# A change to a kernel

A Trainium2 kernel in Tile. Each change is traced through the code before it is run; then its result is given, and at the end why.

## The inputs

From the reference program:

~~~python
D_MODEL = 1024
BATCH = 1
SEQ = 256
DEPTH = 2
GRID_W = 64
CTX_LEN = 256
N_MOD = 9
RMS_EPS = 1e-6
GN_EPS = 1e-6
D_FF = 2816
NA_HEADS = 8
NA_HEAD_DIM = 64
NA_WIDTH = NA_HEADS * NA_HEAD_DIM
WIN_R = 8
WIN_C = 16
HY_WIDTH = D_MODEL - NA_WIDTH
HY_BANDS = 8
HY_EMB = 1 + 2 * HY_BANDS
HY_ORDER = 64
HY_TARGET = 1e-2
HY_FAST_PCT = 0.3
HY_SLOW_PCT = 1.5
EVEN_IN = 3 * NA_WIDTH + 3 * HY_WIDTH
EVEN_CAT = NA_WIDTH + HY_WIDTH
RET_HEADS = 4
RET_KEY_DIM = D_MODEL // RET_HEADS
RET_VAL_DIM = 2 * RET_KEY_DIM
RET_QK = RET_HEADS * RET_KEY_DIM
RET_V = RET_HEADS * RET_VAL_DIM
RET_IN = 2 * RET_QK + 2 * RET_V
RET_CHUNK = 128
ROPE_BASE = 10000.0
kernel_name = "hybrid_na_hyena_retention_dit"
~~~

The reference program's inputs, by name, type and shape:

~~~text
x: float32 [1, 256, 1024]
c: float32 [1, 1024]
ctx: float32 [1, 256, 1024]
c_ctx: float32 [1024]
w_mod: float32 [2, 1024, 9216]
b_mod: float32 [2, 9216]
norm_gain: float32 [2, 3, 1024]
ffn_a_in: float32 [2, 1024, 5632]
ffn_a_out: float32 [2, 2816, 1024]
ffn_b_in: float32 [2, 1024, 5632]
ffn_b_out: float32 [2, 2816, 1024]
even_in: float32 [1, 1024, 3072]
even_out: float32 [1, 1024, 1024]
na_q_gain: float32 [1, 64]
na_k_gain: float32 [1, 64]
na_rpb: float32 [1, 8, 15, 31]
hy_conv_w: float32 [1, 3, 1536]
hy_conv_b: float32 [1, 1536]
hy_fw1: float32 [1, 17, 64]
hy_fb1: float32 [1, 64]
hy_fw2: float32 [1, 64, 64]
hy_fb2: float32 [1, 64]
hy_fw3: float32 [1, 64, 64]
hy_fb3: float32 [1, 64]
hy_fw4: float32 [1, 64, 1024]
hy_freq: float32 [1, 64]
hy_bias: float32 [1, 512]
ret_in: float32 [1, 1024, 6144]
ret_out: float32 [1, 2048, 1024]
ret_logit_f: float32 [1, 4]
ret_logit_b: float32 [1, 4]
~~~

## The kernel

This version passes the check below. Parts that the changes do not touch are left out, as marked.

~~~python
import math
from contextlib import ExitStack
import numpy as np
import concourse.bass as bass
import concourse.tile as tile
from concourse import mybir
F32 = mybir.dt.float32
F32R = mybir.dt.float32r
BF16 = mybir.dt.bfloat16
AF = mybir.ActivationFunctionType
ALU = mybir.AluOpType
AX = mybir.AxisListType
P = 128
D = 1024
KB = D // P
L = 256
TOK = 2 * L
DFF = 2816
NJ = DFF // P
NH = NJ // 2
EPS = 1e-6
MAGIC = 12582912.0
LOG_SET = "natural_log_exp_and_others"
WSLOT = NH * P
C_GAIN = 0
C_BMOD = C_GAIN + 48
C_C2 = C_BMOD + 144
C_CONV = C_C2 + 16
C_QKG = C_CONV + 48
# ... lines 30 to 35 left out
C_ID = C_LOGIT + 8
C_ONE = C_ID + P
C_BLK = C_ONE + P
C_N = C_BLK + P
def _mod_order():
    return [(0, i) for i in range(2, 9)] + [(1, i) for i in range(9)]
# ... lines 42 to 56 stand in the diff
    def page(shape=None, dt=F32, name="page"):
        tag = free.pop(0)
        low[0] = min(low[0], len(free))
        t = pagep.tile(shape or [P, TOK], dt, tag=tag, name=name)
        held[id(t)] = (tag, t)
        return t
    def drop(*ts):
        for t in ts:
            free.append(held.pop(id(t))[0])
    def ps(shape=None, name="ps"):
        return psp.tile(shape or [P, 512], F32, tag="ps", name=name)
    def act(out, in_, func, **k):
        S.activation(out=out, in_=in_, func=func, **k)
    def f(ap):
        return ap.bitcast(F32)
    cst = one.tile([P, C_N], F32, name="cst")
    ident = cst[:, C_ID:C_ID + P]
    ones = cst[:, C_ONE:C_ONE + P]
    blk = cst[:, C_BLK:C_BLK + P]
    epst = one.tile([P, 1], F32, name="epst")
    scb = one.tile([P, 2, D], F32, name="scb")
    junk = one.tile([P, D], BF16, name="junk")
    MOD = [one.tile([P, 9, KB, 2], F32, name=f"mod{l}") for l in range(2)]
    gst = [one.tile([P, KB, 2], F32, name=f"gs{i}") for i in range(2)]
# ... lines 81 to 101 left out
    def w_dma():
        i = wpos["dma"]
        if i >= len(worder):
            return
        ap, n = worder[i]
        t = wraw.tile([P, WSLOT], F32, tag="raw", name="raw")
        SY.dma_start(out=t[:, :n], in_=ap)
        raws[i] = t
        wpos["dma"] += 1
    def w_split():
# ... lines 112 to 118 left out
        hi = whl.tile([P, WSLOT], F32R, tag="hi", name="whi")
        lo = whl.tile([P, WSLOT], F32R, tag="lo", name="wlo")
        act(hi[:, :n], t[:, :n], AF.Copy)
        V.tensor_tensor(out=lo[:, :n], in0=t[:, :n], in1=f(hi[:, :n]), op=ALU.subtract)
# ... lines 123 to 129 stand in the diff
        wpos["get"] += 1
        return hls.pop(i)
    def mm3(o, w, c0, c1, x, x0, x1, start, stop):
        T.matmul(o, lhsT=w[0][:, c0:c1], rhs=x[0][:, x0:x1], start=start, stop=False)
        T.matmul(o, lhsT=w[0][:, c0:c1], rhs=x[1][:, x0:x1], start=False, stop=False)
        T.matmul(o, lhsT=w[1][:, c0:c1], rhs=x[0][:, x0:x1], start=False, stop=stop)
# ... lines 136 to 142 left out
        t = modp.tile([P, D], F32, tag="wm", name="wm")
        SY.dma_start(out=t, in_=I["wmt"][n])
        mtile[n] = t
        mpos["dma"] += 1
    def mod_step(n=1):
        for _ in range(n):
# ... lines 149 to 153 left out
            l, idx, b = mlist[i]
            t = mtile.pop(i)
            bcol = cst[:, C_BMOD + l * 72 + idx * 8 + b:C_BMOD + l * 72 + idx * 8 + b + 1]
            for s in range(1 if (l == 1 and idx >= 5) else 2):
                V.tensor_tensor_reduce(out=junk, in0=t, in1=scb[:, s, :], scale=1.0, scalar=bcol,
                                       op0=ALU.mult, op1=ALU.add,
                                       accum_out=MOD[l][:, idx, b, s:s + 1])
            mpos["get"] += 1
            m_dma()
# ... lines 163 to 168 stand in the diff
    def xs(s, m):
# ... lines 170 to 195 stand in the diff
        drop(acc[s])
        return p
    def norm_chain(s, p):
# ... lines 199 to 215 stand in the diff
        V.scalar_tensor_tensor(out=gst[n % 2][:, :, :ns], in0=MOD[l][:, 3 * n + 1, :, :ns], scalar=1.0,
                               in1=gcol(l, n).unsqueeze(2).to_broadcast([P, KB, ns]),
                               op0=ALU.add, op1=ALU.mult)
# ... lines 219 to 221 left out
        V.tensor_scalar(out=gate[:, :, :ns], in0=MOD[l][:, 3 * n + 2, :, :ns], scalar1=1.0 if n == 1 else 0.5, scalar2=None,
                        op0=ALU.mult)
    H = []
    def h_alloc():
        H.clear()
        for k in range(KB):
            H.append((page(dt=F32R, name="hhi"), page(dt=F32R, name="hlo")))
    def h_free():
        for a in H:
            drop(*a)
        H.clear()
    def hdst(s, k):
        return H[k][0][:, s * L:(s + 1) * L], H[k][1][:, s * L:(s + 1) * L]
# ... lines 235 to 240 stand in the diff
        def stream(self, s):
            p = norm_mm(s)
# ... lines 243 to 251 stand in the diff
            for k in range(lo, hi):
                wt = w[k // per]
# ... lines 254 to 321 stand in the diff
            mm3(p[:, n0:n1], w, k * P, (k + 1) * P, H[k], n0, n1, k == 0, k == KB - 1)
        return p
    def split_to(src, hi, lo):
        act(hi, src, AF.Copy)
        V.tensor_tensor(out=lo, in0=src, in1=f(hi), op=ALU.subtract)
    def ffn(l, n, norm_in, norm_out, lat_only=False):
        w = L if lat_only else TOK
        for h in range(2):
            Gt = []
            def evac(pa, pb):
                sg = page([P, w], name="sg")
                act(sg, pa[:, :w], AF.Silu)
                V.tensor_tensor(out=sg, in0=sg, in1=pb[:, :w], op=ALU.mult)
                g = (page([P, w], F32R, "ghi"), page([P, w], F32R, "glo"))
                split_to(sg, g[0], g[1])
                drop(sg)
# ... lines 338 to 344 stand in the diff
            for j in range(j0, NH):
# ... lines 346 to 352 stand in the diff
                set_gate(l, n)
# ... lines 354 to 397 stand in the diff
            if i == 0:
                T.matmul(p[:64, :L], lhsT=cst[:17, C_FW1:C_FW1 + 64], rhs=cst[:17, C_EMB:C_EMB + L],
                         start=True, stop=True)
            else:
                c0 = C_FW2 if i == 1 else C_FW3
                T.matmul(p[:64, :L], lhsT=cst[:64, c0:c0 + 64], rhs=h, start=True, stop=True)
                drop(h)
            a = page([64, L], name="fa")
            n = page([64, L], name="fn")
            V.tensor_scalar(out=a, in0=p[:64, :L], scalar1=cst[:64, C_FB + 1 + i:C_FB + 2 + i], scalar2=freq,
# ... lines 408 to 419 stand in the diff
            pf = ps(name="pff"), ps(name="pfb")
            for j in range(2):
                T.matmul(pf[j], lhsT=h[:, i * P:(i + 1) * P], rhs=fw4[j], start=True, stop=True)
            hf = page(name="hf")
            hb = page(name="hb")
            V.tensor_tensor(out=hf, in0=pf[0], in1=win[i], op=ALU.mult)
            V.tensor_tensor(out=hb, in0=pf[1], in1=win[i], op=ALU.mult)
            V.tensor_tensor(out=hs[i], in0=hf, in1=hb, op=ALU.add)
            V.tensor_tensor(out=hd[i], in0=hb, in1=hf, op=ALU.subtract)
# ... lines 429 to 436 stand in the diff
                for tb in range(2):
# ... lines 438 to 457 stand in the diff
            pv = p.rearrange("p (s t) -> p s t", s=2)
            col = [cst[:, C_CONV + i * 12 + cb:C_CONV + i * 12 + cb + 1] for i in range(4)]
            act(u.rearrange("p s t -> p (s t)"), p, AF.Identity, scale=col[1], bias=col[3])
            V.scalar_tensor_tensor(out=u[:, :, 1:], in0=pv[:, :, :L - 1], scalar=col[0], in1=u[:, :, 1:],
                                   op0=ALU.mult, op1=ALU.add)
# ... lines 463 to 505 stand in the diff
            rsqrt(y, pss, 1.0 / 64, TOK)
# ... lines 507 to 579 stand in the diff
            q, k = qk[0][b], qk[1][b]
            bias = page([P, 2, 256], name="bias")
            SY.dma_start(out=bias, in_=I["rpb"][h])
# ... lines 583 to 613 left out
        def attend(h, prs, prc, po):
            r = slice(64 * (h % 2), 64 * (h % 2) + 64)
            pt = [page([P, 2, 256], name="pt") for _ in range(2)]
            for qb in range(2):
# ... lines 618 to 620 left out
                for i in range(2):
                    dst = pt[i][:, :, qb * P:(qb + 1) * P]
# ... lines 623 to 632 left out
            for kb in range(4):
                T.matmul(po[r, :L], lhsT=vt[kb][:, h * 64:(h + 1) * 64], rhs=pt[kb // 2][:, kb % 2, :],
                         start=kb == 0, stop=kb == 3)
            for kb in range(2):
# ... lines 637 to 661 stand in the diff
        xl = cst[:, C_LOGIT:C_LOGIT + 8]
        V.tensor_scalar(out=t8[0], in0=xl, scalar1=-1.0, scalar2=None, op0=ALU.mult)
        V.tensor_tensor(out=t8[0], in0=xl, in1=t8[0], op=ALU.max)
        act(t8[1], t8[0], AF.Exp, scale=-1.0)
        V.tensor_scalar(out=t8[0], in0=t8[1], scalar1=2.0, scalar2=None, op0=ALU.add)
        V.reciprocal(out=t8[0], in_=t8[0])
        V.tensor_tensor(out=t8[1], in0=t8[1], in1=t8[0], op=ALU.mult)
        V.tensor_tensor(out=t8[2], in0=t8[1], in1=t8[1], op=ALU.mult)
# ... lines 670 to 673 left out
        V.tensor_tensor(out=t8[0], in0=t8[0], in1=t8[1], op=ALU.mult)
        V.tensor_scalar(out=t8[3], in0=xl, scalar1=-1.0, scalar2=0.0, op0=ALU.mult, op1=ALU.max)
        V.scalar_tensor_tensor(out=t8[0], in0=t8[0], scalar=2.0, in1=t8[3], op0=ALU.mult, op1=ALU.add)
        V.tensor_scalar(out=lg, in0=t8[0], scalar1=-1.0, scalar2=None, op0=ALU.mult)
        lg256 = one.tile([P, 8], F32, name="lg256")
        V.tensor_scalar(out=lg256, in0=lg, scalar1=256.0, scalar2=None, op0=ALU.mult)
        nlg = t8[0]
        rope = page([P, 2, 256], name="rope")
        SY.dma_start(out=rope, in_=I["rope"])
# ... lines 683 to 715 left out
        def decay(h):
            lf, lb = lg[:, h:h + 1], lg[:, 4 + h:5 + h]
            dl, dc, t = page(name="dl"), page(name="dc"), page(name="dt")
# ... lines 719 to 728 left out
        V.tensor_scalar(out=nlg, in0=lg, scalar1=-1.0, scalar2=None, op0=ALU.mult)
        nlb = nlg[:, 4:8]
        def tok_proj(ntb, po, w, kh):
            for tb in range(ntb):
                for k4 in range(4):
                    k = kh * 4 + k4
                    hs_ = slice(tb * P, (tb + 1) * P)
                    ws_ = slice(k4 * 256, (k4 + 1) * 256)
                    T.matmul(po[tb], lhsT=H[k][0][:, hs_], rhs=w[0][:, ws_], start=k == 0, stop=False)
# ... lines 738 to 746 stand in the diff
                for kb in range(2):
                    tb = 2 * i + kb
# ... lines 749 to 751 left out
                dd = (dl, dc)[i]
                V.scalar_tensor_tensor(out=dd, in0=p.rearrange("p a b -> p (a b)"), scalar=1.0 / 16, in1=dd,
                                       op0=ALU.mult, op1=ALU.mult)
# ... lines 755 to 822 stand in the diff
    z = {}
    def featT(x):
        return x.T.reshape(4, 2, P, L).transpose(0, 2, 1, 3).reshape(4, P, 2 * L)
# ... lines 826 to 829 left out
    cst = np.zeros((P, C_N), f4)
# ... lines 831 to 835 left out
    cst[:, C_QKG] = np.tile(g["na_q_gain"][0], 2)
    cst[:, C_QKG + 1] = np.tile(g["na_k_gain"][0], 2)
# ... lines 838 to 849 left out
    cst[:, C_LOGIT + 4:C_LOGIT + 8] = g["ret_logit_b"][0]
    cst[:, C_ID:C_ID + P] = np.eye(P)
    cst[:, C_ONE:C_ONE + P] = 1.0
# ... lines 853 to 859 stand in the diff
        return w.reshape(K // P, P, C // P, P).transpose(2, 1, 0, 3).reshape(C // P, P, K)
    ffi, ffo = [], []
    for l in range(2):
        for nm in "ab":
# ... lines 864 to 869 left out
    def tok_tiles(w):
        C = w.shape[1]
# ... lines 872 to 881 stand in the diff
    wq, wk = wr[:, :1024][:, perm], wr[:, 1024:2048][:, perm]
    vt, gt = tok_tiles(wr[:, 2048:4096]), tok_tiles(wr[:, 4096:6144])
# ... lines 884 to 892 left out
    fwd = [np.cos(ph), np.sin(ph)]
    inv = [np.cos(ph).T / 256, -np.sin(ph).T / 256]
# ... lines 895 to 899 left out
    dc = c[None, :] - c[:, None] + 15
# ... lines 901 to 926 left out
~~~

## The check

Each version is built for the chip and then run in the instruction-level simulator with its race detector on. The run must end, and the outputs must be finite and agree with the reference within bounds. A version can fail by a data race, a semaphore race, a deadlock, NaN or inf, wrong values, a read of memory that it has not written, or a refusal by the build. The simulator fills memory that was never written with NaN and refuses most reads of bytes that still belong to an earlier tile. Tile gives a tile its slot at its first write; tiles of one tag take their slots in the order in which the code first writes them, while other ready work may be reordered; a deadlock over slots is found when the kernel is built.

## Change 1, to the kernel above

~~~diff
--- before.py
+++ after.py
@@ -42,15 +42,16 @@
 def body(ctx, tc, I, out):
     nc = tc.nc
     V, S, T, SY, G = nc.vector, nc.scalar, nc.tensor, nc.sync, nc.gpsimd
-    wraw = ctx.enter_context(tc.tile_pool(name="wraw", bufs=4))
+    wraw = ctx.enter_context(tc.tile_pool(name="wraw", bufs=3))
     whl = ctx.enter_context(tc.tile_pool(name="whl", bufs=4))
     modp = ctx.enter_context(tc.tile_pool(name="modp", bufs=2))
     one = ctx.enter_context(tc.tile_pool(name="one", bufs=1))
     pagep = ctx.enter_context(tc.tile_pool(name="pagep", bufs=1))
     sml = ctx.enter_context(tc.tile_pool(name="sml", bufs=6))
-    psp = ctx.enter_context(tc.tile_pool(name="psp", bufs=8, space=bass.MemoryType.PSUM))
+    psp = ctx.enter_context(tc.tile_pool(name="psp", bufs=7, space=bass.MemoryType.PSUM))
+    pso = ctx.enter_context(tc.tile_pool(name="pso", bufs=1, space=bass.MemoryType.PSUM))
     ctx.enter_context(tc.manual_schedule())
-    NPAGE = 57
+    NPAGE = 60
     free = [f"pg{i}" for i in range(NPAGE)]
     held = {}
     low = [NPAGE]
@@ -123,7 +124,7 @@
         hls[i] = (hi, lo)
         wpos["split"] += 1
         w_dma()
-    def w_get(ahead=2):
+    def w_get(ahead=3):
         i = wpos["get"]
         while wpos["split"] <= min(i + ahead, len(worder) - 1):
             w_split()
@@ -163,6 +164,12 @@
     def mod_need(l, idx):
         while mpos["get"] < len(mlist) and mlist[mpos["get"]][:2] <= (l, idx):
             mod_step()
+    def mark(n):
+        if "dbg" in I:
+            for s in range(2):
+                for m in range(4):
+                    if X[s][m] is not None:
+                        SY.dma_start(out=I["dbg"][n, s, m], in_=X[s][m])
     def gcol(l, n):
         return cst[:, C_GAIN + (l * 3 + n) * 8:C_GAIN + (l * 3 + n) * 8 + 8]
     X = [[None] * 4, [None] * 4]
@@ -170,26 +177,29 @@
         return X[s][m // 2][:, (m % 2) * L:(m % 2 + 1) * L]
     acc = [None, None]
     rr = [None, None]
-    def sumsq(s, m):
+    def sumsq(s, m, late=None):
         if m == 0:
             acc[s] = page([P, L], name="acc")
             act(acc[s], xs(s, 0), AF.Square)
             return
         t = page([P, L], name="sq")
         act(t, xs(s, m), AF.Square)
-        V.tensor_tensor(out=acc[s], in0=acc[s], in1=t, op=ALU.add)
-        drop(t)
+        def add():
+            V.tensor_tensor(out=acc[s], in0=acc[s], in1=t, op=ALU.add)
+            drop(t)
+        if late is None:
+            add()
+        else:
+            late.append(add)
     def rsqrt(y, src, scale, n):
         m = page([P, n], name="rs_m")
-        t = page([P, n], name="rs_t")
-        act(t, src, AF.Ln, scale=scale, bias=epst)
-        act(y, t, AF.Exp, scale=-0.5)
+        act(y, src, AF.Ln, scale=scale, bias=epst)
+        act(y, y, AF.Exp, scale=-0.5)
         V.tensor_scalar(out=m, in0=src, scalar1=scale, scalar2=EPS, op0=ALU.mult, op1=ALU.add)
-        act(t, y, AF.Square)
-        V.tensor_tensor(out=m, in0=m, in1=t, op=ALU.mult)
-        V.tensor_scalar(out=m, in0=m, scalar1=-0.5, scalar2=1.5, op0=ALU.mult, op1=ALU.add)
-        V.tensor_tensor(out=y, in0=y, in1=m, op=ALU.mult)
-        drop(m, t)
+        V.tensor_tensor(out=m, in0=m, in1=y, op=ALU.mult)
+        V.scalar_tensor_tensor(out=m, in0=m, scalar=-0.5, in1=y, op0=ALU.mult, op1=ALU.mult)
+        V.scalar_tensor_tensor(out=y, in0=m, scalar=1.5, in1=y, op0=ALU.add, op1=ALU.mult)
+        drop(m)
     def norm_mm(s):
         p = ps(name="ss")
         T.matmul(p[:, :L], lhsT=ones, rhs=acc[s], start=True, stop=True)
@@ -199,17 +209,15 @@
         rr[s] = page([P, L], name="rr")
         rsqrt(rr[s], p[:, :L], 1.0 / D, L)
     def norm_h(s, k, l, n, dst):
-        sc = gst[n % 2][:, k, s:s + 1]
         sh = MOD[l][:, 3 * n, k, s:s + 1]
         t = page([P, L], name="nh")
-        V.tensor_tensor(out=t, in0=xs(s, k), in1=rr[s], op=ALU.mult)
-        if k % 2:
-            act(t, t, AF.Identity, scale=sc, bias=sh)
-        else:
-            V.tensor_scalar(out=t, in0=t, scalar1=sc, scalar2=sh, op0=ALU.mult, op1=ALU.add)
-        act(dst[0], t, AF.Copy)
-        V.tensor_tensor(out=dst[1], in0=t, in1=f(dst[0]), op=ALU.subtract)
-        drop(t)
+        V.scalar_tensor_tensor(out=t, in0=xs(s, k), scalar=gst[n % 2][:, k, s:s + 1], in1=rr[s],
+                               op0=ALU.mult, op1=ALU.mult)
+        act(dst[0], t, AF.Identity, bias=sh)
+        def low():
+            V.scalar_tensor_tensor(out=dst[1], in0=t, scalar=sh, in1=f(dst[0]), op0=ALU.add, op1=ALU.subtract)
+            drop(t)
+        return low
     def set_gs(l, n):
         mod_need(l, 3 * n + 1)
         ns = 1 if (l, n) == (1, 2) else 2
@@ -235,6 +243,7 @@
     class Norm:
         def __init__(self, l, n, streams=(0, 1)):
             self.l, self.n, self.streams = l, n, streams
+            self.late = []
         def prep(self):
             S.preload_act_table_set(LOG_SET)
             set_gs(self.l, self.n)
@@ -243,9 +252,14 @@
             norm_chain(s, p)
         def blocks(self, s, ks):
             for k in ks:
-                norm_h(s, k, self.l, self.n, hdst(s, k))
+                self.late.append(norm_h(s, k, self.l, self.n, hdst(s, k)))
+                while len(self.late) > 1:
+                    self.late.pop(0)()
         def done(self, s):
             drop(rr[s])
+        def flush(self):
+            while self.late:
+                self.late.pop(0)()
     def out_gemm(acts, nk, tiles_per_m, l, n, lat_only, norm, first_late=0):
         per = nk // tiles_per_m
         def mm(p, c0, c1, w, x0, x1, lo=0, hi=nk):
@@ -254,68 +268,84 @@
                 kk = k % per
                 mm3(p[:, c0:c1], wt, kk * P, (kk + 1) * P, acts[k], x0, x1, k == 0, k == nk - 1)
         def evac(p, c0, s, m):
+            late = []
             V.scalar_tensor_tensor(out=xs(s, m), in0=p[:, c0:c0 + L], scalar=gate[:, m, s:s + 1],
                                    in1=xs(s, m), op0=ALU.mult, op1=ALU.add)
             if norm:
-                sumsq(s, m)
+                sumsq(s, m, late)
+            return late
+        def run(late):
+            for fn in late:
+                fn()
         last_full = KB - 2 if (norm and not lat_only) else KB
         for m in range(last_full):
             w = [w_get() for _ in range(tiles_per_m)]
             p = ps(name="po")
             mm(p, 0, L if lat_only else TOK, w, 0, L if lat_only else TOK)
-            evac(p, 0, 0, m)
+            late = evac(p, 0, 0, m)
             if not lat_only:
-                evac(p, L, 1, m)
+                late += evac(p, L, 1, m)
+            run(late)
             if m == 2 and norm:
                 norm.prep()
-            if m < 6:
+            if m < 4:
                 mod_step()
         if lat_only and norm:
             norm.stream(0)
             h_alloc()
             norm.blocks(0, range(KB))
             norm.done(0)
+            norm.flush()
             return
         if not norm:
             return
-        ws = [[w_get(0) for _ in range(tiles_per_m)] for _ in range(2)]
+        ws = [w_get(3), w_get(1)]
         pp = [ps(name="po") for _ in range(2)]
         for i in range(2):
-            mm(pp[i], 0, L, ws[i], 0, L)
-            evac(pp[i], 0, 0, 6 + i)
-        mm(pp[0], L, TOK, ws[0], L, TOK, 0, nk // 2 + 1)
+            mm(pp[i], 0, L, [ws[i]], 0, L)
+            run(evac(pp[i], 0, 0, 6 + i))
+        cut = nk // 2
+        mm(pp[0], L, TOK, [ws[0]], L, TOK, 0, cut)
         norm.stream(0)
-        mm(pp[0], L, TOK, ws[0], L, TOK, nk // 2 + 1, nk)
-        mm(pp[1], L, TOK, ws[1], L, TOK)
+        mm(pp[0], L, TOK, [ws[0]], L, TOK, cut, nk)
+        mm(pp[1], L, TOK, [ws[1]], L, TOK)
         free_acts()
         h_alloc()
-        norm.blocks(0, (0, 1))
-        evac(pp[0], L, 1, 6)
-        evac(pp[1], L, 1, 7)
-        norm.blocks(0, range(2, KB))
-        norm.done(0)
+        norm.blocks(0, (0,))
+        late = evac(pp[0], L, 1, 6)
+        norm.blocks(0, (1, 2))
+        run(late)
+        late = evac(pp[1], L, 1, 7)
+        norm.blocks(0, (3,))
+        run(late)
     pend_free = []
     def free_acts():
         for a in pend_free:
             drop(*a)
         pend_free.clear()
     def first_group(norm):
-        w = [w_get(0) for _ in range(4)]
+        w = [w_get(0), w_get(0)]
         p = [ps(name="fg") for _ in range(4)]
-        for half in range(2):
-            for k in range(KB):
-                for t in (0, 1) if half == 0 else (2, 3):
-                    mm3(p[t][:, :L], w[t], k * P, (k + 1) * P, H[k], 0, L, k == 0, k == KB - 1)
-                if half == 0 and k == 2:
-                    norm.stream(1)
-                    norm.blocks(1, range(KB))
-                    norm.done(1)
+        for k in range(KB):
+            for t in range(2):
+                mm3(p[t][:, :L], w[t], k * P, (k + 1) * P, H[k], 0, L, k == 0, k == KB - 1)
+            if k == 1:
+                norm.stream(1)
+                norm.blocks(0, range(4, KB))
+                norm.done(0)
+                w += [w_get(0), w_get(0)]
+                norm.blocks(1, range(KB))
+                norm.done(1)
+                norm.flush()
+        for k in range(KB):
+            for t in (2, 3):
+                mm3(p[t][:, :L], w[t], k * P, (k + 1) * P, H[k], 0, L, k == 0, k == KB - 1)
         for half in range(2):
             for k in range(KB):
                 for t in (0, 1) if half == 0 else (2, 3):
                     mm3(p[t][:, L:], w[t], k * P, (k + 1) * P, H[k], L, TOK, k == 0, k == KB - 1)
         return p
-    def in_tile(n0=0, n1=TOK, ahead=2):
+    def in_tile(n0=0, n1=TOK, ahead=3):
         w = w_get(ahead)
         p = ps(name="pi")
         for k in range(KB):
@@ -338,7 +368,7 @@
                 Gt.append(g)
             j0 = 0
             if h == 0 and not lat_only:
-                p = first_group(norm_in)
+                p = norm_in() if callable(norm_in) else first_group(norm_in)
                 evac(p[0], p[1])
                 evac(p[2], p[3])
                 j0 = 2
@@ -346,7 +376,7 @@
                 pa = in_tile(0, w)
                 pb = in_tile(0, w)
                 evac(pa, pb)
-                mod_step()
+                mod_step(2 if (l, n) == (0, 0) else 1)
             if h == 1:
                 h_free()
             if h == 0:
@@ -354,44 +384,13 @@
             pend_free.extend(Gt)
             out_gemm(Gt, NH, 1, l, n, lat_only, norm_out if h == 1 else None)
             free_acts()
-    SY.dma_start(out=cst, in_=I["cst"])
-    for s in range(2):
-        for m in range(4):
-            X[s][m] = page(name=f"x{s}{m}")
-            SY.dma_start(out=X[s][m], in_=I["xt"][s, m])
-    V.memset(epst, EPS)
-    V.tensor_scalar(out=cst[:, C_QKG:C_QKG + 1], in0=cst[:, C_QKG:C_QKG + 1], scalar1=0.125, scalar2=None,
-                    op0=ALU.mult)
-    c2 = cst[:, C_C2:C_C2 + 16]
-    act(c2, c2, AF.Silu)
-    pm = [ps(name="pm") for _ in range(2)]
-    for fb in range(KB):
-        for idx in range(2):
-            t = wraw.tile([P, WSLOT], F32, tag="raw", name="wm0")
-            SY.dma_start(out=t[:, :D], in_=I["wm0"][fb, idx])
-            for k in range(KB):
-                T.matmul(pm[idx][:, 2 * fb:2 * fb + 2], lhsT=t[:, k * P:(k + 1) * P],
-                         rhs=c2[:, 2 * k:2 * k + 2], start=k == 0, stop=k == KB - 1)
-    SY.dma_start(out=scb, in_=I["cbc"])
-    act(scb.rearrange("p a b -> p (a b)"), scb.rearrange("p a b -> p (a b)"), AF.Silu)
-    for idx in range(2):
-        b0 = C_BMOD + idx * 8
-        V.tensor_tensor(out=MOD[0][:, idx], in0=pm[idx][:, :16].rearrange("p (k s) -> p k s", s=2),
-                        in1=cst[:, b0:b0 + 8].unsqueeze(2).to_broadcast([P, KB, 2]), op=ALU.add)
+    FILT = {}
     def hyena_filter():
-        fw4 = page([64, TOK], name="fw4a"), page([64, TOK], name="fw4b")
-        win = [page(name="win") for _ in range(2)]
-        dft = page([P, 2, 256], name="dftc"), page([P, 2, 256], name="dfts")
-        drow = page([1, TOK], name="drow")
-        for i in range(2):
-            SY.dma_start(out=fw4[i], in_=I["fw4"][:, i * TOK:(i + 1) * TOK])
-            SY.dma_start(out=win[i], in_=I["win"][i])
-            SY.dma_start(out=dft[i], in_=I["dft"][i])
-        SY.dma_start(out=drow, in_=I["hyd"])
+        fw4, win, dft, drow = FILT["in"]
         freq = cst[0:64, C_FB:C_FB + 1]
         c1 = 6.28125
-        c2_ = 0.00193500518798828125
-        c3 = 2 * math.pi - c1 - c2_
+        c2 = 0.00193500518798828125
+        c3 = 2 * math.pi - c1 - c2
         h = None
         for i in range(3):
             p = ps(name="pf")
@@ -408,12 +407,13 @@
                             op0=ALU.add, op1=ALU.mult)
             V.tensor_scalar(out=n, in0=a, scalar1=1.0 / (2 * math.pi), scalar2=MAGIC, op0=ALU.mult, op1=ALU.add)
             V.tensor_scalar(out=n, in0=n, scalar1=-MAGIC, scalar2=None, op0=ALU.add)
-            for c in (c1, c2_, c3):
+            for c in (c1, c2, c3):
                 V.scalar_tensor_tensor(out=a, in0=n, scalar=-c, in1=a, op0=ALU.mult, op1=ALU.add)
             V.tensor_scalar(out=a, in0=a, scalar1=math.pi, scalar2=-math.pi, op0=ALU.min, op1=ALU.max)
             h = page([64, L], name="fh")
             act(h, a, AF.Sin)
             drop(a, n)
+            yield
         hs = [page(name="hsum") for _ in range(2)]
         hd = [page(name="hdif") for _ in range(2)]
         for i in range(2):
@@ -429,8 +429,8 @@
             if i == 0:
                 V.tensor_tensor(out=hs[i][0:1, :], in0=hs[i][0:1, :], in1=drow, op=ALU.add)
             drop(hf, hb)
+            yield
         drop(h, drow, *fw4, *win)
-        spec = {}
         for nm, src, tab in (("r", hs, dft[0]), ("i", hd, dft[1])):
             for mb in range(2):
                 p = ps(name="pspec")
@@ -438,20 +438,98 @@
                     T.matmul(p, lhsT=tab[:, tb, mb * P:(mb + 1) * P], rhs=src[tb], start=tb == 0, stop=tb == 1)
                 o = page(name="spec")
                 act(o, p, AF.Copy)
-                spec[nm, mb] = o
-        drop(*hs, *hd, *dft)
-        return spec
-    spec = hyena_filter()
-    n0 = Norm(0, 0)
-    for s in range(2):
-        for m in range(KB):
-            sumsq(s, m)
-    n0.prep()
-    h_alloc()
-    n0.stream(0)
-    n0.blocks(0, range(KB))
-    n0.done(0)
-    ffn(0, 0, n0, Norm(0, 1))
+                FILT[nm, mb] = o
+                yield
+            drop(*src, tab)
+    def start():
+        SY.dma_start(out=cst, in_=I["cst"])
+        for m in range(4):
+            X[0][m] = page(name=f"x0{m}")
+            SY.dma_start(out=X[0][m], in_=I["xt"][0, m])
+        fw4 = page([64, TOK], name="fw4a"), page([64, TOK], name="fw4b")
+        win = [page(name="win") for _ in range(2)]
+        dft = page([P, 2, 256], name="dftc"), page([P, 2, 256], name="dfts")
+        drow = page([1, TOK], name="drow")
+        FILT["in"] = fw4, win, dft, drow
+        for i in range(2):
+            SY.dma_start(out=fw4[i], in_=I["fw4"][:, i * TOK:(i + 1) * TOK])
+            SY.dma_start(out=win[i], in_=I["win"][i])
+        SY.dma_start(out=drow, in_=I["hyd"])
+        for m in range(4):
+            X[1][m] = page(name=f"x1{m}")
+            SY.dma_start(out=X[1][m], in_=I["xt"][1, m])
+        for i in range(2):
+            SY.dma_start(out=dft[i], in_=I["dft"][i])
+        V.memset(epst, EPS)
+        V.tensor_scalar(out=cst[:, C_QKG:C_QKG + 1], in0=cst[:, C_QKG:C_QKG + 1], scalar1=0.125, scalar2=None,
+                        op0=ALU.mult)
+        c2 = cst[:, C_C2:C_C2 + 16]
+        act(c2, c2, AF.Silu)
+        for _ in range(3):
+            w_dma()
+        wm = []
+        def wm_dma():
+            n = len(wm)
+            if n < 4 * KB:
+                t = page(name="wm0")
+                SY.dma_start(out=t, in_=I["wm0"][n // 4, n % 4])
+                wm.append(t)
+        fl = hyena_filter()
+        next(fl)
+        for m in range(0, 4):
+            sumsq(0, m)
+        next(fl)
+        for m in range(4, KB):
+            sumsq(0, m)
+        next(fl)
+        S.preload_act_table_set(LOG_SET)
+        h_alloc()
+        while len(free) > 8:
+            wm_dma()
+        p0 = norm_mm(0)
+        for m in range(0, KB):
+            sumsq(1, m)
+        next(fl)
+        norm_chain(0, p0)
+        next(fl)
+        p1 = norm_mm(1)
+        norm_chain(1, p1)
+        w = [w_get(0) for _ in range(4)]
+        pg = [ps(name="fg") for _ in range(4)]
+        pm = pso.tile([P, KB, 2, 2], F32, tag="po", name="pmod")
+        for fb in range(KB + 1):
+            if fb < KB:
+                for i in range(4):
+                    t = wm[4 * fb + i]
+                    idx, kh = divmod(i, 2)
+                    for k4 in range(4):
+                        k = kh * 4 + k4
+                        T.matmul(pm[:, fb, idx, :], lhsT=t[:, k4 * P:(k4 + 1) * P],
+                                 rhs=c2[:, 2 * k:2 * k + 2], start=k == 0, stop=k == KB - 1)
+                for i in range(4):
+                    drop(wm[4 * fb + i])
+                    wm_dma()
+                b0 = C_BMOD + fb
+                V.tensor_tensor(out=MOD[0][:, 0:2, fb, :], in0=pm[:, fb],
+                                in1=cst[:, b0:b0 + 9:8].unsqueeze(2).to_broadcast([P, 2, 2]), op=ALU.add)
+                V.tensor_scalar(out=gst[0][:, fb, :], in0=MOD[0][:, 1, fb, :], scalar1=1.0,
+                                scalar2=cst[:, C_GAIN + fb:C_GAIN + fb + 1], op0=ALU.add, op1=ALU.mult)
+                for fn in [norm_h(s, fb, 0, 0, hdst(s, fb)) for s in range(2)]:
+                    fn()
+            if fb:
+                k = fb - 1
+                for t in range(4):
+                    mm3(pg[t], w[t], k * P, (k + 1) * P, H[k], 0, TOK, k == 0, k == KB - 1)
+            next(fl, None)
+        for _ in fl:
+            pass
+        drop(*rr)
+        SY.dma_start(out=scb, in_=I["cbc"])
+        act(scb.rearrange("p a b -> p (a b)"), scb.rearrange("p a b -> p (a b)"), AF.Silu)
+        return pg
+    nm = {(l, n): Norm(l, n) for l in range(2) for n in range(3)}
+    ffn(0, 0, start, nm[0, 1])
+    mark(0)
     def mixer0(norm_in, norm_out):
         def conv(p, cb, name):
             u = page([P, 2, L], name=name)
@@ -463,43 +541,17 @@
             V.scalar_tensor_tensor(out=u[:, :, :L - 1], in0=pv[:, :, 1:], scalar=col[2], in1=u[:, :, :L - 1],
                                    op0=ALU.mult, op1=ALU.add)
             return u
-        zT = [page(name="zT") for _ in range(4)]
-        def z_block(j, p1, pv):
-            a = conv(p1, 4 + j, "x1c")
-            b = conv(pv, 8 + j, "vc")
-            V.tensor_tensor(out=a, in0=a, in1=b, op=ALU.mult)
-            drop(b)
-            return a
-        def z_trans(j, z):
-            p = ps([P, 4, P], name="pzt")
-            zz = z.rearrange("p s t -> p (s t)")
-            for tb in range(4):
-                T.transpose(p[:, tb, :], zz[:, tb * P:(tb + 1) * P], ident)
-            drop(z)
-            for tb in range(4):
-                act(zT[tb][:, j * P:(j + 1) * P], p[:, tb, :], AF.Copy)
-        p = first_group(norm_in)
-        z = [z_block(0, p[0], p[1]), z_block(1, p[2], p[3])]
-        for j in (2, 3):
-            p1 = in_tile()
-            pv = in_tile()
-            z_trans(j - 2, z[j - 2])
-            z.append(z_block(j, p1, pv))
+        qk = [[], []]
+        vt = []
         x0c = []
-        for j in range(4):
-            p = in_tile()
-            if j < 2:
-                z_trans(2 + j, z[2 + j])
-            x0c.append(conv(p, j, "x0c"))
-        dft = [page([P, 2, 256], name="dft") for _ in range(4)]
-        for i in range(4):
-            SY.dma_start(out=dft[i], in_=I["dft"][i])
-        S.preload_act_table_set(LOG_SET)
-        qk = [[], []]
-        def qk_block(w, p):
+        zT = []
+        z = {}
+        def qk_sq(p):
             sq = page(name="qsq")
             act(sq, p, AF.Square)
-            pss = ps(name="qss")
+            return sq
+        def qk_norm(w, p, sq):
+            pss = pso.tile([P, 512], F32, tag="po", name="qss")
             T.matmul(pss, lhsT=blk, rhs=sq, start=True, stop=True)
             drop(sq)
             y = page(name="qy")
@@ -507,73 +559,26 @@
             V.scalar_tensor_tensor(out=y, in0=p, scalar=cst[:, C_QKG + w:C_QKG + w + 1], in1=y,
                                    op0=ALU.mult, op1=ALU.mult)
             qk[w].append(y)
-        prev = None
-        for w in range(2):
-            for b in range(4):
-                p = in_tile()
-                if prev:
-                    qk_block(*prev)
-                prev = (w, p)
-        vt = [page(name="vt") for _ in range(4)]
-        pv = [ps(name="pv") for _ in range(4)]
-        for c in range(2):
-            for kh in range(2):
-                w = w_get()
-                for tb in range(4):
-                    o = pv[tb][:, c * 256:(c + 1) * 256]
-                    for k4 in range(4):
-                        k = kh * 4 + k4
-                        hs_ = slice(tb * P, (tb + 1) * P)
-                        ws_ = slice(k4 * 256, (k4 + 1) * 256)
-                        T.matmul(o, lhsT=H[k][0][:, hs_], rhs=w[0][:, ws_], start=k == 0, stop=False)
-                        T.matmul(o, lhsT=H[k][0][:, hs_], rhs=w[1][:, ws_], start=False, stop=False)
-                        T.matmul(o, lhsT=H[k][1][:, hs_], rhs=w[0][:, ws_], start=False, stop=k == KB - 1)
-                if prev:
-                    qk_block(*prev)
-                    prev = None
-        for tb in range(4):
-            act(vt[tb], pv[tb], AF.Copy)
-        h_free()
+        def z_block(j, p1, pv):
+            a = conv(p1, 4 + j, "x1c")
+            b = conv(pv, 8 + j, "vc")
+            V.tensor_tensor(out=a, in0=a, in1=b, op=ALU.mult)
+            drop(b)
+            z[j] = a
+        def z_trans(j):
+            if not zT:
+                zT.extend(page(name="zT") for _ in range(4))
+            p = ps([P, 4, P], name="pzt")
+            zz = z[j].rearrange("p s t -> p (s t)")
+            for tb in range(4):
+                T.transpose(p[:, tb, :], zz[:, tb * P:(tb + 1) * P], ident)
+            drop(z.pop(j))
+            for tb in range(4):
+                act(zT[tb][:, j * P:(j + 1) * P], p[:, tb, :], AF.Copy)
         cat = {}
         def cat_put(i, src):
             cat[i] = (page(dt=F32R, name="chi"), page(dt=F32R, name="clo"))
             split_to(src, *cat[i])
-        Y = {}
-        for s in range(2):
-            for mb in range(2):
-                pz = [ps(name="pz") for _ in range(2)]
-                for i in range(2):
-                    for tb in range(2):
-                        T.matmul(pz[i], lhsT=dft[i][:, tb, mb * P:(mb + 1) * P], rhs=zT[2 * s + tb],
-                                 start=tb == 0, stop=tb == 1)
-                hr, hi = spec["r", mb], spec["i", mb]
-                yr, yi, t = page(name="yr"), page(name="yi"), page(name="yt")
-                V.tensor_tensor(out=yr, in0=pz[0], in1=hr, op=ALU.mult)
-                V.tensor_tensor(out=t, in0=pz[1], in1=hi, op=ALU.mult)
-                V.tensor_tensor(out=yr, in0=yr, in1=t, op=ALU.add)
-                V.tensor_tensor(out=yi, in0=pz[0], in1=hi, op=ALU.mult)
-                V.tensor_tensor(out=t, in0=pz[1], in1=hr, op=ALU.mult)
-                V.tensor_tensor(out=yi, in0=yi, in1=t, op=ALU.subtract)
-                drop(t)
-                Y[s, mb] = (yr, yi)
-        drop(*zT)
-        drop(*spec.values())
-        for cb in range(4):
-            p = ps(name="py")
-            for s in range(2):
-                n = 0
-                for i in range(2):
-                    for mb in range(2):
-                        T.matmul(p[:, s * L:(s + 1) * L], lhsT=Y[s, mb][i][:, cb * P:(cb + 1) * P],
-                                 rhs=dft[2 + i][:, mb, :], start=n == 0, stop=n == 3)
-                        n += 1
-            t = x0c[cb].rearrange("p s t -> p (s t)")
-            V.tensor_tensor(out=t, in0=t, in1=p, op=ALU.mult)
-            cat_put(4 + cb, t)
-            drop(x0c[cb])
-        for y in Y.values():
-            drop(*y)
-        drop(*dft)
         def scores(h):
             b = h // 2
             r = slice(64 * (h % 2), 64 * (h % 2) + 64)
@@ -637,25 +642,126 @@
                 T.matmul(po[r, L:], lhsT=vt[2 + kb][:, h * 64:(h + 1) * 64], rhs=ptc[:, kb, :],
                          start=kb == 0, stop=kb == 1)
             drop(*pt, ptc, prc, *prs)
-        cur = scores(0)
-        po = None
-        for h in range(8):
-            nxt = scores(h + 1) if h < 7 else None
+        scored = {}
+        po = {}
+        def sc(h):
+            scored[h] = scores(h)
+        def at(h):
             if h % 2 == 0:
-                po = ps(name="pao")
-            attend(h, *cur, po)
+                po[0] = pso.tile([P, 512], F32, tag="po", name="pao")
+            attend(h, *scored.pop(h), po[0])
             if h % 2:
-                cat_put(h // 2, po)
-            cur = nxt
-        drop(*vt, *qk[0], *qk[1])
+                cat_put(h // 2, po[0])
+                drop(qk[0][h // 2], qk[1][h // 2])
+        p = first_group(norm_in)
+        todo = [(i % 2, p[i]) for i in range(4)]
+        sqs = [qk_sq(todo[0][1])]
+        def qk_step():
+            if todo:
+                w, pp = todo.pop(0)
+                sq = sqs.pop(0)
+                if todo:
+                    sqs.append(qk_sq(todo[0][1]))
+                qk_norm(w, pp, sq)
+        for i in range(4):
+            todo.append((i % 2, in_tile()))
+            qk_step()
+            if i % 2:
+                qk_step()
+        pv = [ps(name="pv") for _ in range(4)]
+        for c in range(2):
+            for kh in range(2):
+                w = w_get()
+                for tb in range(4):
+                    o = pv[tb][:, c * 256:(c + 1) * 256]
+                    for k4 in range(4):
+                        k = kh * 4 + k4
+                        hs_ = slice(tb * P, (tb + 1) * P)
+                        ws_ = slice(k4 * 256, (k4 + 1) * 256)
+                        T.matmul(o, lhsT=H[k][0][:, hs_], rhs=w[0][:, ws_], start=k == 0, stop=False)
+                        T.matmul(o, lhsT=H[k][0][:, hs_], rhs=w[1][:, ws_], start=False, stop=False)
+                        T.matmul(o, lhsT=H[k][1][:, hs_], rhs=w[0][:, ws_], start=False, stop=k == KB - 1)
+                if c == 0:
+                    qk_step()
+        for tb in range(4):
+            vt.append(page(name="vt"))
+            act(vt[tb], pv[tb], AF.Copy)
+        pc = {}
+        plan = {0: [(sc, 0)], 1: [(z_block, 0)], 2: [(at, 0), (z_trans, 0)], 3: [(z_block, 1), (sc, 1)],
+                4: [(at, 1), (z_trans, 1)], 5: [(z_block, 2), (sc, 2)], 6: [(at, 2), (z_trans, 2)],
+                7: [(z_block, 3), (sc, 3)], 8: [(at, 3), (z_trans, 3)], 9: [(sc, 4)], 10: [(at, 4)], 11: [(sc, 5)]}
+        for i in range(12):
+            pc[i] = in_tile()
+            if i >= 8:
+                x0c.append(conv(pc.pop(i), i - 8, "x0c"))
+            for fn, j in plan[i]:
+                if fn is z_block:
+                    z_block(j, pc.pop(2 * j), pc.pop(2 * j + 1))
+                else:
+                    fn(j)
+        h_free()
+        dft = [page([P, 2, 256], name="dft") for _ in range(4)]
+        for i in range(4):
+            SY.dma_start(out=dft[i], in_=I["dft"][i])
+        Y = {}
+        def fwd(s, mb):
+            pz = [ps(name="pz") for _ in range(2)]
+            for i in range(2):
+                for tb in range(2):
+                    T.matmul(pz[i], lhsT=dft[i][:, tb, mb * P:(mb + 1) * P], rhs=zT[2 * s + tb],
+                             start=tb == 0, stop=tb == 1)
+            hr, hi = FILT["r", mb], FILT["i", mb]
+            yr, yi, t = page(name="yr"), page(name="yi"), page(name="yt")
+            V.tensor_tensor(out=yr, in0=pz[0], in1=hr, op=ALU.mult)
+            V.tensor_tensor(out=t, in0=pz[1], in1=hi, op=ALU.mult)
+            V.tensor_tensor(out=yr, in0=yr, in1=t, op=ALU.add)
+            V.tensor_tensor(out=yi, in0=pz[0], in1=hi, op=ALU.mult)
+            V.tensor_tensor(out=t, in0=pz[1], in1=hr, op=ALU.mult)
+            V.tensor_tensor(out=yi, in0=yi, in1=t, op=ALU.subtract)
+            drop(t)
+            Y[s, mb] = (yr, yi)
+        def inv(cb):
+            p = ps(name="py")
+            for s in range(2):
+                n = 0
+                for i in range(2):
+                    for mb in range(2):
+                        T.matmul(p[:, s * L:(s + 1) * L], lhsT=Y[s, mb][i][:, cb * P:(cb + 1) * P],
+                                 rhs=dft[2 + i][:, mb, :], start=n == 0, stop=n == 3)
+                        n += 1
+            t = x0c[cb].rearrange("p s t -> p (s t)")
+            V.tensor_tensor(out=t, in0=t, in1=p, op=ALU.mult)
+            cat_put(4 + cb, t)
+            drop(x0c[cb])
+        at(5)
+        sc(6)
+        fwd(0, 0)
+        fwd(0, 1)
+        sc(7)
+        at(6)
+        fwd(1, 0)
+        fwd(1, 1)
+        at(7)
+        drop(*zT, *vt)
+        for cb in range(4):
+            inv(cb)
+        for y in Y.values():
+            drop(*y)
+        drop(*dft)
+        drop(*[FILT[a, b] for a in "ri" for b in range(2)])
+        if "dbg" in I:
+            for i in range(8):
+                for x in range(2):
+                    SY.dma_start(out=I["dbgc"][i, x], in_=f(cat[i][x]))
         set_gate(0, 1)
         pend_free.extend(cat.values())
-        out_gemm([cat[i] for i in (4, 5, 6, 7, 0, 1, 2, 3)], KB, 1, 0, 1, False, norm_out)
-    n2 = Norm(0, 2)
-    n1 = Norm(0, 1)
-    mixer0(n1, n2)
-    ffn(0, 2, n2, Norm(1, 0))
-    ffn(1, 0, Norm(1, 0), Norm(1, 1))
+        out_gemm([cat[i] for i in range(KB)], KB, 1, 0, 1, False, norm_out)
+    mixer0(nm[0, 1], nm[0, 2])
+    mark(2)
+    ffn(0, 2, nm[0, 2], nm[1, 0])
+    mark(3)
+    ffn(1, 0, nm[1, 0], nm[1, 1])
+    mark(4)
     def mixer1(norm_in, norm_out):
         lg = one.tile([P, 8], F32, name="lg")
         t8 = [one.tile([P, 8], F32, name=f"t8{i}") for i in range(4)]
@@ -738,9 +844,9 @@
                     T.matmul(po[tb], lhsT=H[k][0][:, hs_], rhs=w[1][:, ws_], start=False, stop=False)
                     T.matmul(po[tb], lhsT=H[k][1][:, hs_], rhs=w[0][:, ws_], start=False, stop=k == KB - 1)
         ro = []
-        D_ = decay(0)
-        for h in range(4):
-            dl, dc = D_
+        hd = {"D": decay(0)}
+        def scores(h):
+            dl, dc = hd["D"]
             pt = [(page([P, 2, L], F32R, "phi"), page([P, 2, L], F32R, "plo")) for _ in range(2)]
             for i in range(2):
                 p = ps([P, 2, L], name="pst")
@@ -755,68 +861,94 @@
                 split_to(dd, pt[i][0].rearrange("p a b -> p (a b)"), pt[i][1].rearrange("p a b -> p (a b)"))
             drop(dl, dc, *kT[h], qT[h])
             if h < 3:
-                D_ = decay(h + 1)
+                hd["D"] = decay(h + 1)
             else:
                 drop(*dist)
-            vh = [(page(dt=F32R, name="vhi"), page(dt=F32R, name="vlo")) for _ in range(4)]
-            pv = [ps(name="pv") for _ in range(4)]
-            for c in range(2):
-                for kh in range(2):
-                    tok_proj(4, [q[:, c * 256:(c + 1) * 256] for q in pv], w_get(), kh)
-            for tb in range(4):
-                split_to(pv[tb], *vh[tb])
-            pg = [ps(name="pg") for _ in range(2)]
-            for c in range(2):
-                for kh in range(2):
-                    tok_proj(2, [q[:, c * 256:(c + 1) * 256] for q in pg], w_get(), kh)
-            sg = [page(name="sgate") for _ in range(2)]
-            for qb in range(2):
-                act(sg[qb], pg[qb], AF.Silu)
+            return pt
+        def tiles(ntb, po, n):
+            c, kh = divmod(n, 2)
+            tok_proj(ntb, [q[:, c * 256:(c + 1) * 256] for q in po], w_get(), kh)
+            mod_step()
+        def pv_norm(h, qb, pt, vh):
+            p = ps(name="po")
+            for kb in range(4):
+                a = [pt[kb // 2][x][:, kb % 2, qb * P:(qb + 1) * P] for x in range(2)]
+                T.matmul(p, lhsT=a[0], rhs=vh[kb][0], start=kb == 0, stop=False)
+                T.matmul(p, lhsT=a[0], rhs=vh[kb][1], start=False, stop=False)
+                T.matmul(p, lhsT=a[1], rhs=vh[kb][0], start=False, stop=kb == 3)
+            st = sml.tile([P, 6], F32, tag="bn", name="bn")
+            mv = sml.tile([P, 2], F32, tag="mv", name="mv")
+            y = sml.tile([P, 4], F32, tag="gy", name="gy")
+            V.bn_stats(out=st, in_=p)
+            V.bn_aggr(out=mv, in_=st)
+            act(y[:, 1:2], mv[:, 1:2], AF.Ln, bias=epst)
+            act(y[:, 0:1], y[:, 1:2], AF.Exp, scale=-0.5)
+            V.tensor_scalar(out=y[:, 1:2], in0=mv[:, 1:2], scalar1=EPS, scalar2=y[:, 0:1],
+                            op0=ALU.add, op1=ALU.mult)
+            V.tensor_tensor(out=y[:, 1:2], in0=y[:, 1:2], in1=y[:, 0:1], op=ALU.mult)
+            V.tensor_scalar(out=y[:, 1:2], in0=y[:, 1:2], scalar1=-0.5, scalar2=1.5, op0=ALU.mult, op1=ALU.add)
+            V.tensor_tensor(out=y[:, 0:1], in0=y[:, 0:1], in1=y[:, 1:2], op=ALU.mult)
+            o = page(name="on")
+            V.tensor_scalar(out=o, in0=p, scalar1=mv[:, 0:1], scalar2=y[:, 0:1], op0=ALU.subtract, op1=ALU.mult)
+            return o
+        def gate_mul(o, pgq):
+            sg = page(name="sgate")
+            act(sg, pgq, AF.Silu)
+            V.tensor_tensor(out=o, in0=o, in1=sg, op=ALU.mult)
+            drop(sg)
+        def o_trans(h, os):
             rot = [(page([P, 2, L], F32R, "rohi"), page([P, 2, L], F32R, "rolo")) for _ in range(2)]
             for qb in range(2):
-                p = ps(name="po")
-                for kb in range(4):
-                    a = [pt[kb // 2][x][:, kb % 2, qb * P:(qb + 1) * P] for x in range(2)]
-                    T.matmul(p, lhsT=a[0], rhs=vh[kb][0], start=kb == 0, stop=False)
-                    T.matmul(p, lhsT=a[0], rhs=vh[kb][1], start=False, stop=False)
-                    T.matmul(p, lhsT=a[1], rhs=vh[kb][0], start=False, stop=kb == 3)
-                st = sml.tile([P, 6], F32, tag="bn", name="bn")
-                mv = sml.tile([P, 2], F32, tag="mv", name="mv")
-                y = sml.tile([P, 4], F32, tag="gy", name="gy")
-                V.bn_stats(out=st, in_=p)
-                V.bn_aggr(out=mv, in_=st)
-                act(y[:, 0:1], mv[:, 1:2], AF.Sqrt, bias=epst)
-                V.reciprocal(out=y[:, 0:1], in_=y[:, 0:1])
-                V.tensor_scalar(out=y[:, 1:2], in0=mv[:, 1:2], scalar1=EPS, scalar2=y[:, 0:1],
-                                op0=ALU.add, op1=ALU.mult)
-                V.tensor_tensor(out=y[:, 1:2], in0=y[:, 1:2], in1=y[:, 0:1], op=ALU.mult)
-                V.tensor_scalar(out=y[:, 1:2], in0=y[:, 1:2], scalar1=-0.5, scalar2=1.5, op0=ALU.mult, op1=ALU.add)
-                V.tensor_tensor(out=y[:, 0:1], in0=y[:, 0:1], in1=y[:, 1:2], op=ALU.mult)
-                o = page(name="on")
-                V.tensor_scalar(out=o, in0=p, scalar1=mv[:, 0:1], scalar2=y[:, 0:1], op0=ALU.subtract, op1=ALU.mult)
-                V.tensor_tensor(out=o, in0=o, in1=sg[qb], op=ALU.mult)
                 pt2 = ps([P, 4, P], name="pot")
                 for j in range(4):
-                    T.transpose(pt2[:, j, :], o[:, j * P:(j + 1) * P], ident)
-                drop(o)
+                    T.transpose(pt2[:, j, :], os[qb][:, j * P:(j + 1) * P], ident)
+                drop(os[qb])
                 for i in range(2):
                     split_to(pt2[:, 2 * i:2 * i + 2, :], rot[i][0][:, :, qb * P:(qb + 1) * P],
                              rot[i][1][:, :, qb * P:(qb + 1) * P])
+            ro.extend(rot)
+        prev = None
+        pt = scores(0)
+        for h in range(4):
+            pv = [ps(name="pv") for _ in range(4)]
+            for n in range(4):
+                tiles(4, pv, n)
+                if n == 0 and prev:
+                    o_trans(h - 1, prev)
+            vh = []
+            for tb in range(4):
+                vh.append((page(dt=F32R, name="vhi"), page(dt=F32R, name="vlo")))
+                split_to(pv[tb], *vh[tb])
+            pg = [ps(name="pg") for _ in range(2)]
+            tiles(2, pg, 0)
+            if h < 3:
+                npt = scores(h + 1)
+            tiles(2, pg, 1)
+            os = [pv_norm(h, qb, pt, vh) for qb in range(2)]
+            tiles(2, pg, 2)
+            tiles(2, pg, 3)
             for a in vh + pt:
                 drop(*a)
-            drop(*sg)
-            ro += rot
+            for qb in range(2):
+                gate_mul(os[qb], pg[qb])
+            S.preload_act_table_set(LOG_SET)
+            prev = os
+            pt = npt
+        hd["last"] = prev
         h_free()
         set_gate(1, 1)
+        o_trans(3, hd["last"])
         acts = [(r[0][:, j, :], r[1][:, j, :]) for r in ro for j in range(2)]
         pend_free.extend(ro)
         out_gemm(acts, 16, 2, 1, 1, True, norm_out)
-    mixer1(Norm(1, 1), Norm(1, 2, (0,)))
+    mixer1(nm[1, 1], nm[1, 2])
     X[1] = [None] * 4
+    mark(5)
     free_acts()
     ffn(1, 2, None, None, lat_only=True)
     for m in range(4):
         SY.dma_start(out=out[m], in_=X[0][m])
+    print("pages left at the tightest:", low[0])
 def _layout(inp):
     g = {k: np.asarray(v) for k, v in inp.items()}
     f4 = np.float32
@@ -853,7 +985,8 @@
     cst[:, C_BLK:C_BLK + P] = np.kron(np.eye(2), np.ones((64, 64)))
     z["cst"] = cst
     wm = g["w_mod"]
-    z["wm0"] = wm[0, :, :2 * D].reshape(KB, P, 2, KB, P).transpose(3, 2, 1, 0, 4).reshape(KB, 2, P, D)
+    z["wm0"] = wm[0, :, :2 * D].reshape(KB, P, 2, KB, P).transpose(3, 2, 1, 0, 4).reshape(KB, 2, P, 2, 512).transpose(
+        0, 1, 3, 2, 4).reshape(KB, 4, P, 512)
     z["wmt"] = np.concatenate([wm[l, :, i * D:(i + 1) * D].T.reshape(KB, P, D) for l, i in _mod_order()])
     def feat_tiles(w, n):
         K, C = w.shape
@@ -872,10 +1005,10 @@
         return w.reshape(2, 4, P, C // 256, 256).transpose(3, 0, 2, 1, 4).reshape(C // 256 * 2, P, D)
     we = g["even_in"][0]
     fe = feat_tiles(we, 0)
-    order = [16, 20, 17, 21, 18, 22, 19, 23, 12, 13, 14, 15, 0, 1, 2, 3, 4, 5, 6, 7]
+    order = [0, 4, 1, 5, 2, 6, 3, 7]
+    hyo = [16, 20, 17, 21, 18, 22, 19, 23, 12, 13, 14, 15]
     eo = g["even_out"][0]
-    eo = np.concatenate([eo[512:], eo[:512]])
-    z["ev"] = np.concatenate([fe[order], tok_tiles(we[:, 1024:1536]), feat_tiles(eo, 0)])
+    z["ev"] = np.concatenate([fe[order], tok_tiles(we[:, 1024:1536]), fe[hyo], feat_tiles(eo, 0)])
     wr = g["ret_in"][0]
     perm = np.concatenate([h * 256 + np.concatenate([np.arange(64), 128 + np.arange(64), 64 + np.arange(64),
                                                      192 + np.arange(64)]) for h in range(4)])
~~~

### Trace

1. Hunks in order.
- Pools: `wraw` 4 to 3; `psp` 8 to 7 plus `pso` 1; `NPAGE` 57 to 60; `w_get` ahead 2 to 3.
- `mark`: DMAs to `I["dbg"]`, only if that key exists.
- `sumsq`, `rsqrt`, `norm_h`, `Norm`: deferred closures, one scratch page fewer.
- `out_gemm`, `first_group`: later norm blocks, `ws` counts, `cut`.
- `ffn`: `norm_in()` if callable. `start`: prologue, generator filter, 512-column `wm0`.
- `mixer0`: attention first, interleaved by `plan`; `pso` holds `qss` and `pao`.
- `mixer1`: split into `scores`, `tiles`, `pv_norm`, `gate_mul`, `o_trans`.
- `_layout`: `wm0`, `order`, `hyo`, `eo`.

2. Space. PSUM is 7 + 1 = 8 banks, all that exist. SBUF: pages gain 3 x 2048 = 6144 B and `wraw` loses 11 x 128 x 4 = 5632 B, so +512 B per partition. Visible sums: `wraw` 16896, `whl` 2 x 4 x 5632 = 45056, `modp` 8192, pages 122880, `scb` 8192, `junk` 2048, both `MOD` 1152. With `cst` near 4.4 KB (inferred, some offsets are left out) and about 1 KB of small tiles, the total is near 209.8 KB against about 212992 B. It appears to fit, with some 3 KB spare.

3. Pages in `start`. X[0] 4, filter inputs 7, X[1] 4, `h` 1, `acc[0]` 1, H 16: 33 held, 27 free. `while len(free) > 8` issues 19 `wm0` loads. `norm_mm(0)` drops `acc[0]` (9 free) and `acc[1]` takes one (8). The fourth `next(fl)` takes `hs` 2, `hd` 2, `hf`, `hb`: 2 free, then 4. `norm_chain(0)` takes `rr` and `rs_m`: 2, then 3. The fifth `next(fl)` reaches 1 and returns to 3. `norm_mm(1)` gives 4, and `norm_chain(1)` ends at 3. Trip fb=0 swaps four `wm0` pages one for one, and two `nh` pages leave 1. `next(fl, None)` then frees six. The list never empties. At fb=7, wm[28..31] exist, since 19 + 4 x 7 exceeds 32.

4. Is `wm0` indexed as stored? The reshape gives (fb, idx, P, kh, 512), and the transpose gives (fb, idx, kh, P, 512), flattened to `idx*2+kh`. The reader uses `divmod(i, 2)`, and `k = kh * 4 + k4` covers 0..7 with `start=k == 0`. `cst[:, b0:b0 + 9:8]` is two columns, the biases for idx 0 and 1. The shapes [P,2,2] agree. `gst[0][:, fb, :]` is written before `norm_h` at that fb, and H[k] is read by `mm3` one trip later.

5. PSUM in `start`: the V read `pm[:, fb]` shares its bank with the next PE write. Both go through one tile, so Tile orders them. Each group closes before the next `start`. The Trainium skill's PSUM page says `first_mm` clears bits, not data, so earlier columns survive.

6. Arithmetic. `rsqrt`: m = v, v*y, -0.5*v*y*y, then (m + 1.5)*y, the same Newton step. `norm_h`: hi = round(t + sh), low = (t + sh) - hi. `pv_norm` replaces Sqrt and reciprocal by Ln and Exp(-0.5), again with Newton. V operands have at most one PSUM input: `split_to(po[0])` reads PSUM plus SBUF.

7. Deferred lows: can a matmul read H before its low half is written? After `out_gemm`, blocks 0..3 are issued and only low 3 is pending. `first_group` reads H[0] and H[1], then at `k == 1` issues blocks 4..7 and stream 1, then `flush()`. H[2] onward is read afterwards. `nm` passes the same object to producer and consumer, so pending closures are not lost. `done(0)` drops `rr[0]` once on either path. Deferred closures read only `t`, `sh` and hi. Closed.

8. `acc[1]` needs all eight squares before `norm.stream(1)`. The adds for m=6 and m=7 run through `run(late)` at the end of `out_gemm`. Closed.

9. `mixer0` order: `order` gives q0,k0,q1,k1..., matching `todo`'s `i % 2`. `hyo` gives x1/v pairs and then x0, matching `plan` with `4 + j`, `8 + j` and `i - 8`. `cat` in natural order matches the unswapped `eo`. `qk_step` runs 1+2+1+2+2 = 8 times, so every `qss` precedes `pao`. Each `pao` is copied at the odd head before the next even head allocates. `drop(qk...)` follows both heads' scores.

10. `psp` with 7, by first write: fg0, fg1, ss, fg2, fg3, pi0..pi3, pv0..pv3; fg0 is last read at i=0, fg1 at i=1, pi0 at i=3. Live peak is pv 4 plus two, 6. In `mixer1`: pv 4 + pot 2 = 6, then pg 2, score tiles, po 2. The hidden lines of `scores` in `mixer0` and the q/k part of `mixer1` cannot be counted.

11. Pages in `mixer0`: at i=11, X 8, spec 4, H 16, vt 4, zT 4, x0c 4, cat 4 and q/k 4 make 48, plus the scores results, about 51 of 60 before hidden temporaries. In `mixer1` at h=2: X 4, H 16, pt 4, ro 8, vh 8, npt 4, plus a head's q/k, decay and `dist`: about 49 plus `dist`. No overrun shows.

12. `whl` slots. With ahead 3, tiles i..i+3 fill four slots at `w_get` of i; i-1's matmuls already stand in the code. `ws = [w_get(3), w_get(1)]` stays within i..i+3, and `first_group` reuses slots i and i+1 after their matmuls. `tiles` consumes each tile at once.

13. One place exceeds this: `out_gemm(acts, 16, 2, ...)`. `w = [w_get() for _ in range(tiles_per_m)]` gets g and splits to g+3, then gets g+1 and splits g+4, into tile g's slot, before `mm` of g is written in the code. Is that a cycle? The matmuls of g need hi/lo of g, `acts` and a free `ps` bank, all from earlier code. None needs hi or lo of g+4. PE can finish g, release the slot, and let S write hi[g+4] and V lo[g+4]. V's `evac` behind lo[g+4] is not needed by those matmuls. Tile gives the slot at first write and may advance other ready work, so the matmuls go ahead. This is a stall, not a cycle, unless allocation followed code order strictly across tags, which the stated rule does not say.

14. `w_dma` after each split: raw i+3 takes the slot of raw i, whose two readers precede it. `mod_step` past the list's end is already reached before the change, in the last `ffn`, so its guard (in left-out lines) exists.

15. Weighing: no read before write, race or wrong index appears. The riskiest new access is hi[g+4] in the two-tile `out_gemm`; it closes because `mm3` on tile g depends only on earlier writes. Page and space margins hold on what is printed, with hidden temporaries as the remaining doubt. The forecast is a pass, with a slot deadlock at build as the main alternative.

Verdict before the run: it passes the check (chance of passing: 69 in 100).

### Result

The version passed the check.

## Why change 1 passed

A near version read memory that it had not written, or went out of bounds:

~~~text
RuntimeError: Attempt to read data for sbuf tensor hlo_3092 (id: 462) accessed memory that's potentially conflicting with
  - hlo_206 (line 61, 
~~~

From that version to this one:

~~~diff
--- before.py
+++ after.py
@@ -528,5 +528,6 @@
         act(scb.rearrange("p a b -> p (a b)"), scb.rearrange("p a b -> p (a b)"), AF.Silu)
         return pg
-    ffn(0, 0, start, Norm(0, 1))
+    nm = {(l, n): Norm(l, n) for l in range(2) for n in range(3)}
+    ffn(0, 0, start, nm[0, 1])
     mark(0)
     def mixer0(norm_in, norm_out):
@@ -756,11 +757,9 @@
         pend_free.extend(cat.values())
         out_gemm([cat[i] for i in range(KB)], KB, 1, 0, 1, False, norm_out)
-    n2 = Norm(0, 2)
-    n1 = Norm(0, 1)
-    mixer0(n1, n2)
+    mixer0(nm[0, 1], nm[0, 2])
     mark(2)
-    ffn(0, 2, n2, Norm(1, 0))
+    ffn(0, 2, nm[0, 2], nm[1, 0])
     mark(3)
-    ffn(1, 0, Norm(1, 0), Norm(1, 1))
+    ffn(1, 0, nm[1, 0], nm[1, 1])
     mark(4)
     def mixer1(norm_in, norm_out):
@@ -943,5 +942,5 @@
         pend_free.extend(ro)
         out_gemm(acts, 16, 2, 1, 1, True, norm_out)
-    mixer1(Norm(1, 1), Norm(1, 2, (0,)))
+    mixer1(nm[1, 1], nm[1, 2])
     X[1] = [None] * 4
     mark(5)
~~~

The change splits each normalised block in two: `norm_h` writes the high half and returns `low`, which `Norm.blocks` keeps in `self.late`, running it one block later. After `out_gemm` issues blocks 0, (1, 2) and 3 of stream 0, the closure for block 3 is still pending in the producer's object.

Only that object's next `blocks` or `flush` writes `H[3][1][:, :L]`. `first_group` calls `norm.blocks(0, range(4, KB))` at `k == 1`, so it runs before the matmuls read `H[3]`, provided `norm` is the same object. `nm = {(l, n): Norm(l, n) ...}` guarantees that.

The near version passed `Norm(0, 1)` to `ffn` and a fresh `n1` to `mixer0`, and had the same split for (1, 0) and (1, 1). The fresh object had an empty `late`. Its stream-1 closures still wrote the other half of the page, but the stream-0 half was never written and kept an earlier tile's bytes. This agrees with `hlo_3092` conflicting with `hlo_206`; the block, likely `H[3]`, and the producer pair, likely (0, 1), are not named. The deciding rule, no read of bytes that belong to an earlier tile, comes from the message. `rr` lives outside the class, so only `late` was lost.

On a chip. No chip run of this version is shown, and a pass in the simulator leaves that open.

The trace in hindsight. Step 7 decided it: it found "only low 3 is pending" and closed on "`nm` passes the same object to producer and consumer", exactly what the near version lacked. 

Recounted and confirmed: 33 held and 27 free pages, 19 loads, eight `qk_step` calls, 48 pages at i=11.

Step 2 rested on an inferred `cst` size; step 11 on hidden temporaries; step 10 could not count hidden lines; step 14 relied on an unseen guard. The pass settles space, page and bank counts in the build and simulator, and settles step 13: splitting tile g+4 before `mm` of tile g made no slot cycle. Step 15 ranked that above the object identity as the riskiest access, although the near version broke on the latter.

To carry over. When a change defers a tile's write into a closure held on an object, check that the code which later runs the closures gets that same object, and that the closure runs before the first read.
